# A change to a kernel

A Trainium2 kernel in raw Bass. Each change is traced through the code before it is run; then its result is given, and at the end why.

## The inputs

From the reference program:

~~~python
D_MODEL = 1024
BATCH = 1
SEQ = 256
DEPTH = 1
D_MIX = D_MODEL
D_CONV = D_MIX // 2
CONV_GROUPS = 8
CONV_GROUP_DIM = D_CONV // CONV_GROUPS
CONV_WIDTH = 3
GDN_HEADS = 4
GDN_HEAD_DIM = (D_MIX - D_CONV) // GDN_HEADS
GDN_WIDTH = GDN_HEADS * GDN_HEAD_DIM
GDN_CONV_WIDTH = 4
GDN_CHUNK = 64
D_FF = 2816
NORM_EPS = 1e-6
D_IN_PROJ = 3 * D_CONV + 4 * GDN_WIDTH + 2 * GDN_HEADS
CONV_DIM = 1024
CONV_KERNEL = 31
N_HEADS = 8
QK_NOPE_DIM = 128
QK_ROPE_DIM = 64
V_HEAD_DIM = 128
Q_LORA_RANK = 384
KV_LORA_RANK = 256
ROPE_THETA = 10000.0
Q_BLOCK = 128
D_FF_2 = 4 * D_MODEL
N_BRANCHES = 2
EPS = 1e-6
IN_WIDTHS = (2 * CONV_DIM, Q_LORA_RANK, KV_LORA_RANK, QK_ROPE_DIM, N_BRANCHES * D_MODEL)
IN_DIM = sum(IN_WIDTHS)
IN_SPLIT = tuple(int(v) for v in np.cumsum(IN_WIDTHS)[:-1])
_drawn_inputs = setup_inputs
def setup_inputs(seed=0):
    out = dict(first_inputs(seed))
    for name, value in second_inputs(seed + 1).items():
        if name != "x":
            out[name + "_2"] = value
    return out
def setup_inputs(seed=0):
    import zlib
    import numpy as np
    out = dict(_drawn_inputs(seed))
    spreads = {}
    factors = {'gdn_A_log': 3.783,
     'gdn_dt_bias': 8.0,
     'gdn_out_norm': 3.848,
     'ffn2_norm': 3.378,
     'b_ada_2': 3.886,
     'g_pre_mix_2': 7.503,
     'g_post_mix_2': 8.0,
     'g_pre_mlp_2': 8.0,
     'g_post_mlp_2': 8.0,
     'conv_b_2': 52.902,
     'conv_norm_g_2': 7.974,
     'conv_norm_b_2': 64.0,
     'q_norm_g_2': 8.0,
     'kv_norm_g_2': 8.0}
    for name, (base, spread) in spreads.items():
        noise = np.random.default_rng([zlib.crc32(name.encode()), seed]).standard_normal(out[name].shape)
        drawn = base * np.exp(spread * noise) if base else spread * noise
        out[name] = __import__('jax').numpy.asarray(drawn.astype(out[name].dtype))
    for name, factor in factors.items():
        out[name] = (out[name] * factor).astype(out[name].dtype)
    return out
~~~

## The kernel

This version passes the check below. Parts that the changes do not touch are left out, as marked.

~~~python
from contextlib import ExitStack
import numpy as np
import concourse.bass as bass
from concourse import mybir
F32 = mybir.dt.float32
F32R = mybir.dt.float32r
BF16 = mybir.dt.bfloat16
I32 = mybir.dt.int32
ACT = mybir.ActivationFunctionType
ALU = mybir.AluOpType
AX_X = mybir.AxisListType.X
P = 128
T = 256
D = 1024
KT = D // P
# ... lines 16 to 27 left out
NH = 8
NOPE = 128
ROPE = 64
# ... lines 31 to 37 left out
N_VEC = 21
ATT_SCALE = float((NOPE + ROPE) ** -0.5)
SLOTS = 3
SLAB = 2048
# ... lines 42 to 45 left out
C = {}
# ... lines 47 to 51 left out
N_CONST = _at
N_CONST_FIRST = C["swap"]
N_CONST_BOTH = C["upper"]
VECS = {}
# ... lines 56 to 61 left out
    VECS[_name] = (_g, _rows[_g])
    _rows[_g] += _n
_rows[2] = _rows[3] = 124
STAGE_ROWS = tuple(_rows)
# ... lines 66 to 129 left out
    for phase in ("attn_out", "conv_out", "w_out"):
# ... lines 131 to 157 left out
for _sem, _stages in SEQUENCES.items():
# ... lines 159 to 162 left out
PLAN = slab_plan()
# ... lines 164 to 166 left out
    FIRST.setdefault(_phase, _s)
N_SLABS = len(PLAN)
MIX_COL = [1536, 1792, 2048, 2304, 2560, 2816, -1, 512, 768, 1024, 1280, 0, 256, 3072, 3328]
KEY_BANKS, VALUE_BANKS = (0, 1, 6, 7), (4, 5, 0, 1)
MIX_AB = 6
OUT_ORDER = ((0, 0), (0, 1), (1, 0), (1, 1))
# ... lines 173 to 179 stand in the diff
    return {"uq": 3, "ukv": 2}.get(phase, 1)
def landed(s):
    return 16 * sum(slab_dmas(n) for n in range(s % SLOTS, s + 1, SLOTS))
def two_pi():
    c1 = 6.28125
    c2 = float((np.float32(2 * np.pi - c1).view(np.uint32) & np.uint32(0xFFFFF000)).view(np.float32))
# ... lines 186 to 188 left out
        self.engine, self.semaphore, self.n = engine, semaphore, 0
# ... lines 190 to 194 left out
def slab_floats(s):
    phase, step = PLAN[s]
    if phase == "mix" and step == MIX_AB:
        return KT * P
    if phase == "uq":
        return 3 * 512
    return SLAB
def two_blocks(nc, a):
    with ExitStack() as ctx:
        def sem(name):
            return ctx.enter_context(nc.semaphore(name))
        def sb(name, shape, dt=F32, where=ctx):
            return where.enter_context(nc.sbuf_tensor(name, shape, dt))
        con = sb("con", [P, N_CONST])
        raw = sb("raw", [P, SLOTS, SLAB])
        wh = sb("wh", [P, SLOTS, SLAB], F32R)
        wl = sb("wl", [P, SLOTS, SLAB], F32R)
        resid = sb("resid", [P, KT, T])
        xh = sb("xh", [P, KT, T], F32R)
        xl = sb("xl", [P, KT, T], F32R)
# ... lines 215 to 226 left out
        a_log = sb("a_log", [4, 2])
# ... lines 228 to 239 left out
        ps = [ctx.enter_context(nc.psum_tensor(f"ps{i}", [P, 512], F32)) for i in range(8)]
        def const(name, width, rows=P):
# ... lines 242 to 244 left out
        def col(name, t, rows=P):
# ... lines 246 to 265 left out
        qkv = tiles(w1(12 * T), 12)
        w_sq = w1(2048)
        sq = tiles(w_sq, KT)
# ... lines 269 to 307 left out
        stage = tiles(lt_mat[:, 0:5 * P], 5)
# ... lines 309 to 319 left out
        def S(name):
            name = SHARED.get(name, (name, 0))[0]
            if name not in named:
                named[name] = sem("s_" + name)
            return named[name]
        def at(name, count):
            return S(name), count + SHARED.get(name, (name, 0))[1]
        slot_loaded = [sem(f"slot{i}_loaded") for i in range(SLOTS)]
        high_done = sem("high_done")
        low_done = sem("low_done")
# ... lines 330 to 334 left out
        rows = {n: w.rearrange("(k p) n -> p k n", p=P) for n, w in dram.items()}
        x_rows = a["x"][0].rearrange("(k p) n -> p k n", p=P)
# ... lines 337 to 340 left out
        def _(sp):
            def slot(s, k):
                n = SLAB if k != 3 else 1536
                return raw[:, s % SLOTS, 0:n].rearrange("p (k m) -> p k m", k=k)
            def free(s):
                if not isinstance(s, int) or s >= SLOTS:
                    sp.wait_ge(low_done, s - SLOTS + 1)
            def wide(s, slot_of, w, c0):
                free(s)
                sp.dma_start(slot(slot_of, KT), rows[w][:, :, bass.ds(c0, 256)]).then_inc(slot_loaded[slot_of % SLOTS], 16)
            def deep(s, slot_of, w, step):
                free(s)
                sp.dma_start(slot(slot_of, 2), rows[w][:, bass.ds(step * 2, 2), :]).then_inc(slot_loaded[slot_of % SLOTS], 16)
            def modulation(step):
# ... lines 355 to 368 stand in the diff
                    s = s0 + 3 * start - 1
                    wide(s + i * 3, s, w_in, i * 256 + 256 * start)
                    wide(s + 1 + i * 3, s + 1, w_in, i * 256 + (D_FF + 256 * start))
                    deep(s + 2 + i * 3, s + 2, w_out, i + (start - 1))
# ... lines 373 to 379 stand in the diff
                if n == MIX_AB:
                    free(s)
                    dst = raw[:, s % SLOTS, 0:KT * P].rearrange("p (k m) -> p k m", k=KT)
                    for m, c in ((0, 3584), (32, 3588)):
                        sp.dma_start(dst[:, :, m:m + HEADS], rows["w_mix_in"][:, :, c:c + HEADS])\
                            .then_inc(slot_loaded[s % SLOTS], 16)
                else:
                    wide(s, s, "w_mix_in", c0)
# ... lines 388 to 390 left out
            for n in range(4):
                wide(FIRST["mix_out"] + n, FIRST["mix_out"] + n, "w_mix_out", 256 * n)
            ffn("ffn2", "ffn2_w_in", "ffn2_w_out", 2)
            uq = rows["w_uq_2"].rearrange("p k (h c) -> p k h c", c=NOPE + ROPE)
            ukv = rows["w_ukv_2"].rearrange("p k (h c) -> p k h c", c=2 * P)
            column = {"gate_b": ("w_in_2", 3776), "gate_a": ("w_in_2", 2752), "attn_out": ("w_attn_out_2", 0),
                      "conv_out": ("w_conv_out_2", 0), "w_out": ("w_out_2", 0)}
            for s in range(FIRST["glu"], FIRST["mlp_in"]):
                phase, n = PLAN[s]
                if phase == "glu":
                    wide(s, s, "w_in_2", 1024 * (n % 2) + 256 * (n // 2))
                elif phase in column:
# ... lines 403 to 406 left out
                elif phase == "lat":
                    free(s)
                    for m, c, width in ((0, gq + 512, 128), (128, gq + 640, ROPE), (192, gq + 640, ROPE)):
                        sp.dma_start(slot(s, KT)[:, :, m:m + width], rows["w_in_2"][:, :, c:c + width])\
                            .then_inc(slot_loaded[s % SLOTS], 16)
                elif phase == "uq":
                    free(s)
                    for k in range(3):
                        dst = slot(s, 3)[:, k, :]
                        if n < 2:
                            dst, src = dst.rearrange("p (h c) -> p h c", h=4), uq[:, k, 4 * n:4 * n + 4, 0:NOPE]
                        else:
                            dst, src = dst.rearrange("p (h c) -> p h c", h=NH), uq[:, k, :, NOPE:NOPE + ROPE]
                        sp.dma_start(dst, src).then_inc(slot_loaded[s % SLOTS], 16)
                else:
                    free(s)
                    for k in range(2):
                        dst = slot(s, 2)[:, k, :].rearrange("p (h c) -> p h c", h=NH)
                        sp.dma_start(dst, ukv[:, k, :, n * P:(n + 1) * P]).then_inc(slot_loaded[s % SLOTS], 16)
# ... lines 426 to 433 left out
            for n, (half, tk) in enumerate(OUT_ORDER):
                sp.wait_ge(*at("out_ready", n + 1))
                sp.dma_start(out_rows[:, tk, half * 512:(half + 1) * 512], upad_out[:, tk, half * 512:(half + 1) * 512])\
                    .then_inc(S("stored"), 16)
            sp.wait_ge(*at("stored", 64))
        @block.gpsimd
        def _(pool):
# ... lines 441 to 444 left out
            def modulation(step):
                flat = ada_raw[:, :, :].rearrange("p k m -> p (k m)")
                pool.wait_ge(*at("ada_loaded", step * 16 + 16))
                pool.tensor_tensor(ada_raw[:, :, :], ada_raw[:, :, :], c_act[:, :].unsqueeze(2).to_broadcast([P, KT, 256]),
                                   ALU.mult).then_inc(S("ada_part"), 1)
                pool.wait_ge(*at("ada_part", step * 3 + 1))
                pool.tensor_tensor(flat[:, 0:1024], flat[:, 0:1024], flat[:, 1024:2048], ALU.add).then_inc(S("ada_part"), 1)
                pool.wait_ge(*at("ada_part", step * 3 + 2))
                pool.tensor_tensor(flat[:, 0:512], flat[:, 0:512], flat[:, 512:1024], ALU.add).then_inc(S("ada_part"), 1)
                pool.wait_ge(*at("ada_part", step * 3 + 3))
                if not isinstance(step, int) or step:
                    pool.wait_ge(*at("ada_taken", step))
                pool.tensor_tensor(ada_sum[:, :], flat[:, 0:256], flat[:, 256:512], ALU.add).then_inc(S("ada_free"), 1)
            def squares(n, ready, dst):
                for b in range(4):
                    pool.wait_ge(*at(ready, b + 1))
# ... lines 461 to 469 stand in the diff
            for n in range(ADA_MIX - 1):
                modulation(FF_STEPS - 1 + n)
            pool.wait_ge(*at("mix_evac", 13))
            body = mpad[:, :, 2:2 + T]
            ps_(pool.tensor_tensor(body, body, cc[:, :, :], ALU.mult))
            ps_.sync()
            for k in range(3):
                for t in range(4):
                    dst = cc if k == 0 else g_row
                    ins = pool.tensor_scalar(dst[:, t, :], mpad[:, t, k:k + T], col("conv_short_w", 4 * k + t), 0.0, ALU.mult,
# ... lines 480 to 487 left out
            pool.tensor_tensor(sq[:, 4:8, :], cc[:, :, :], cc[:, :, :], ALU.mult).then_inc(S("short_sq"), 1)
            modulation(FF_STEPS + 2)
            squares("n3", "mix_resid", sq)
# ... lines 491 to 499 left out
            ang, turns, part = tap_mem[:, 0, :], tap_mem[:, 1, :], w_v[:, 0:T]
            def step(ins):
# ... lines 502 to 507 left out
            for dst, quarter, shift in ((sines, 0.0, 0.0), (cosines, 0.25, float(np.float32(np.pi / 2)))):
# ... lines 509 to 511 left out
                src = ang
                for c in (c1, c2, c3):
                    step(pool.tensor_scalar(part, turns, -c, 0.0, ALU.mult, ALU.add))
                    step(pool.tensor_tensor(dst, part, src, ALU.add))
                    src = dst
# ... lines 517 to 523 left out
            for group in POOL_TILES:
                pool.wait_ge(*at("glu", group[-1] // 2 + 1))
                sums = conv[:, group[0]:group[-1] + 1, :]
                for k in range(TAPS):
# ... lines 528 to 535 left out
                    if k:
                        ins = pool.tensor_tensor(sums, sums, tap_mem[:, :, :], ALU.add)
# ... lines 538 to 548 left out
        def _(act):
            st = Steps(act, s_astep)
            def cast(s):
                act.wait_ge(slot_loaded[s % SLOTS], landed(s))
                if s >= SLOTS:
                    act.wait_ge(taken, s - SLOTS + 1)
                n = slab_floats(s)
                act.activation(wh[:, s % SLOTS, 0:n], raw[:, s % SLOTS, 0:n], ACT.Copy).then_inc(high_done, 1)
            def cast_in_loop(s, i, per, count):
                act.wait_ge(slot_loaded[s % SLOTS], i * (16 * count) + landed(s))
                act.wait_ge(taken, i * per + (s - SLOTS + 1))
                act.activation(wh[:, s % SLOTS, :], raw[:, s % SLOTS, :], ACT.Copy).then_inc(high_done, 1)
            def norm_in(n, ready, gain):
                for t in range(KT):
                    if t % 2 == 0:
                        act.wait_ge(*at(ready, t // 2 + 1))
                    act.activation(xh[:, t, :], resid[:, t, :], ACT.Copy, scale=col(gain, t)).then_inc(S(n + "_xh"), 1)
            def root(n, src, dst, width):
                act.wait_ge(*at(n + "_stat", 1))
                act.activation(dst, src, ACT.Sqrt, scale=1.0 / width, bias=eps[0:dst.shape[0], :]).then_inc(S(n + "_std"), 1)
            def ffn(name):
# ... lines 570 to 573 left out
                def round_hidden(count):
                    act.wait_ge(*at(name + "_h", count))
                    act.activation(fh[:, :, :], pair(hid[:, 3, :]), ACT.Copy).then_inc(S(name + "_fh"), 1)
                cast(s0 + 3)
                silu(1)
                if name == "ffn1":
                    g, r = VECS["c_2"]
                    act.wait_ge(*at("vec", 2))
                    act.activation(c_act[:, :], vec[:, g * P + r:g * P + r + KT], ACT.Silu).then_inc(S("c_act"), 1)
                cast(s0 + 4)
# ... lines 584 to 586 left out
                    cast_in_loop(s + 3, i, 3, 1)
                    silu(i + 2)
                    cast_in_loop(s + 4, i, 3, 1)
                    act.wait_ge(taken, i * 3 + (s + 3))
                    round_hidden(i + 2)
                    cast_in_loop(s + 5, i, 3, 1)
# ... lines 593 to 621 stand in the diff
            ffn("ffn1")
            norm_in("n2", "ffn1_resid", "mix_norm")
            cast(FIRST["mix"] + 2)
            root("n2", ps[6][:, 0:T], std[:, :], D)
            s0 = FIRST["mix"]
            def silu_qkv(n):
                act.wait_ge(*at("conv4_done", 2 * (n + 1)))
                act.activation(qkv[:, 2 * n:2 * n + 2, :], qkv[:, 2 * n:2 * n + 2, :], ACT.Silu).then_inc(S("qkv_silu"), 1)
                if n < 4:
# ... lines 631 to 633 left out
                    act.activation(sq[:, 2 * n:2 * n + 2, :], qkv[:, 2 * n:2 * n + 2, :], ACT.Square).then_inc(S("qk_sq"), 1)
            for n in range(6):
                cast(s0 + n + 3)
                if n:
                    silu_qkv(n - 1)
            cast(s0 + 6 + 3)
            silu_qkv(5)
            root("qk", ps[0][0:8, 0:T], small[0:8, 6, :], 1)
            act.wait_ge(*at("small_loaded", 32))
# ... lines 643 to 650 left out
            for n in range(2):
                act.wait_ge(*at("g_spread", n + 1))
                act.activation(g_row[:, 2 * n:2 * n + 2, :], pair(ps[n][:, :]), ACT.Copy).then_inc(S("g_row"), 1)
# ... lines 654 to 674 left out
            with act.Fori(0, LEVELS - 1) as i:
                act.wait_ge(*at("inv_x", i * 2 + 2))
                act.activation(x_mat[:, 512:1024], ps[1][:, :], ACT.Copy).then_inc(S("inv_xa"), 1)
            act.wait_ge(*at("w_mm", 1))
            act.activation(x_mat[:, 0:512], ps[1][:, :], ACT.Copy).then_inc(S("w_t"), 1)
            root("short", ps[6][0:8, 0:T], small[0:8, 6, :], 64)
            act.wait_ge(*at("s_mm", 1))
            act.activation(state, ps[2][:, :], ACT.Copy).then_inc(S("state"), 1)
            act.wait_ge(*at("o_mm", 1))
            act.activation(o_t[:, :, 0:CH], tiles(ps[3][:, :], 4), ACT.Copy).then_inc(S("o_t"), 1)
            cast(s0 + 13 + 3)
            act.wait_ge(*at("o_mm", 2))
            act.activation(o_t[:, :, CH:2 * CH], tiles(ps[2][:, :], 4), ACT.Copy).then_inc(S("o_t"), 1)
            act.wait_ge(*at("o_t", 2))
            act.activation(sq[:, 0:4, :], o_t[:, :, :], ACT.Square).then_inc(S("o_sq"), 1)
            root("o", ps[3][0:8, 0:T], small[0:8, 6, :], DH)
            for n in range(2):
                act.wait_ge(*at("short_out", n + 1))
                act.wait_ge(taken, FIRST["mix_out"])
                act.activation(xh[:, 2 * n:2 * n + 2, :], cb[:, 2 * n:2 * n + 2, :], ACT.Copy).then_inc(S("mo_xh"), 1)
# ... lines 695 to 698 left out
            for n in range(2):
                act.wait_ge(*at("gdn_out", n + 1))
                act.activation(xh[:, 4 + 2 * n:6 + 2 * n, :], o_t[:, 2 * n:2 * n + 2, :], ACT.Copy).then_inc(S("mo_xh"), 1)
# ... lines 702 to 706 left out
            for t in range(KT):
                act.wait_ge(*at("ffn2_resid", t // 2 + 1))
                act.activation(qn[:, t, :], resid[:, t, :], ACT.Square, scale=col("final_norm", t)).then_inc(S("fg_sq"), 1)
# ... lines 710 to 712 left out
            for t in range(KT):
                act.wait_ge(*at("h_f", t + 1))
                act.activation(xh[:, t, :], kn[:, t, :], ACT.Identity, bias=ada[:, t:t + 1]).then_inc(S("h_xh"), 1)
# ... lines 716 to 727 left out
            for n in range(3):
                cast(s + n + 3)
                act.wait_ge(taken, s + n + 1)
                bank = ps[4 + n % 2]
                if n < 2:
                    act.activation(lat[:, 2 * n:2 * n + 2, :], pair(bank[:, :]), ACT.Copy).then_inc(S("lat"), 1)
                else:
                    act.activation(lat[:, 4, :], bank[:, 0:T], ACT.Copy).then_inc(S("lat"), 1)
                    act.activation(kr_raw, bank[:, T:2 * T], ACT.Copy).then_inc(S("lat"), 1)
            act.wait_ge(*at("lat", 4))
            act.activation(lat_sq, lat[:, :, :], ACT.Square).then_inc(S("lat_sq"), 1)
            def gate_logits(phase, n, bank):
# ... lines 740 to 742 left out
                act.activation(gate_mem[phase][:, 2 * n:2 * n + 2, :], pair(bank[:, :]), ACT.Copy).then_inc(S("logits"), 1)
# ... lines 744 to 747 left out
            for t in range(5):
                act.wait_ge(*at("lat_n", 1))
                gain = col("q_norm_g_2", t) if t < 3 else col("kv_norm_g_2", t - 3)
                act.activation(yh[:, t, :], lat[:, t, :], ACT.Copy, scale=gain).then_inc(S("lat_yh"), 1)
            gate_logits("gate_b", 1, ps[4])
            gate_logits("gate_b", 2, ps[5])
            for n in range(3):
# ... lines 755 to 758 left out
                for b in range(2):
                    act.activation(dst[:, 2 * b:2 * b + 2, :], pair(ps[2 * n + b][:, :]), ACT.Copy).then_inc(S("q"), 1)
# ... lines 761 to 763 left out
            for b, bank in enumerate(KEY_BANKS):
                act.activation(kn[:, 2 * b:2 * b + 2, :], pair(ps[bank][:, :]), ACT.Copy).then_inc(S("k"), 1)
# ... lines 766 to 768 left out
            for b, bank in enumerate(VALUE_BANKS):
                act.activation(v[:, b // 2, (b % 2) * 512:(b % 2 + 1) * 512], ps[bank][:, :], ACT.Copy).then_inc(S("v"), 1)
# ... lines 771 to 786 left out
            def attn_probs(h):
                act.wait_ge(*at("att_turned", h + 1))
                act.activation(prob_t[h % 2], ps[2 + h % 2][:, 0:3 * P], ACT.Copy).then_inc(S("att_pt"), 1)
            def attn_out(h):
# ... lines 791 to 793 left out
                act.activation(yh[:, h, :], ps[4 + h % 2][:, 0:T], ACT.Copy).then_inc(S("o_yh"), 1)
# ... lines 795 to 817 left out
            for t in range(KT):
# ... lines 819 to 822 left out
                act.activation(xh[:, t, :], conv[:, t, :], ACT.Copy).then_inc(S("c_xh"), 1)
# ... lines 824 to 826 left out
            for n in range(4):
                cast(FIRST["conv_out"] + n + 3)
                act.wait_ge(*at("mixed", n + 1))
                act.activation(yh[:, 2 * n:2 * n + 2, :], kn[:, 2 * n:2 * n + 2, :], ACT.Copy).then_inc(S("w_yh"), 1)
            for n in range(4):
                s = FIRST["w_out"] + n
                act.wait_ge(taken, s + 1)
                act.activation(conv[:, 2 * n:2 * n + 2, :], pair(ps[4 + n % 2][:, :]), ACT.Copy).then_inc(S("y"), 1)
# ... lines 835 to 844 left out
            for t in range(KT):
                act.wait_ge(*at("h2_f", t + 1))
                act.activation(xh[:, t, :], qn[:, t, :], ACT.Identity, bias=ada[:, 24 + t:25 + t]).then_inc(S("h2_xh"), 1)
# ... lines 848 to 860 left out
            for k in range(MLP_STEPS - SLOTS, MLP_STEPS):
                s = s0 + 2 * k - 1
                if s + 3 < N_SLABS:
                    cast(s + 3)
                act.wait_ge(taken, s + 2)
                square(k + 1)
                if s + 4 < N_SLABS:
                    cast(s + 4)
# ... lines 869 to 872 left out
            for n, (half, tk) in enumerate(OUT_ORDER):
                act.wait_ge(*at("turned", n + 1))
                act.activation(upad_out[:, tk, half * 512:(half + 1) * 512], ps[4 + n % 2 + 2 * (n // 2)][:, :], ACT.Copy)\
                    .then_inc(S("out_ready"), 1)
        @block.vector
        def _(dve):
            st = Steps(dve, s_vstep)
            def sub(s):
                n = slab_floats(s)
                dve.wait_ge(high_done, s + 1)
                dve.tensor_tensor(wl[:, s % SLOTS, 0:n], raw[:, s % SLOTS, 0:n], wh[:, s % SLOTS, 0:n].bitcast(F32),
                                  ALU.subtract).then_inc(low_done, 1)
            def sub_in_loop(s, i, per):
# ... lines 886 to 893 stand in the diff
            def inverse(n, dst, src):
                dve.wait_ge(*at(n + "_std", 1))
                dve.reciprocal(dst, src).then_inc(S(n + "_rstd"), 1)
                dve.wait_ge(*at(n + "_rstd", 1))
            def scaled(dst, bank, r=rstd):
                return dve.tensor_tensor(dst, pair(bank[:, :]), spread(r[:, :], 2), ALU.mult)
            def ffn(name, n):
# ... lines 901 to 911 left out
                def rest(count):
                    dve.wait_ge(*at(name + "_fh", count))
                    dve.tensor_tensor(fl[:, :, :], pair(hid[:, 3, :]), fh[:, :, :].bitcast(F32), ALU.subtract)\
# ... lines 915 to 917 left out
                if name == "ffn1":
                    dve.wait_ge(*at("vec_turned", 2))
                    for g in range(4):
                        ins = dve.tensor_copy(vec[:, g * P:g * P + STAGE_ROWS[g]], ps[1][:, g * P:g * P + STAGE_ROWS[g]])
# ... lines 922 to 935 left out
                    sub_in_loop(s + 5, i, 3)
                s = s0 + 3 * FF_STEPS - 1
                dve.wait_ge(taken, s + 1)
                for b in range(4):
                    dve.scalar_tensor_tensor(resid[:, 2 * b:2 * b + 2, :], pair(ps[b][:, :]), 0.5,
# ... lines 941 to 955 stand in the diff
            dve.wait_ge(*at("ffn1_resid", 4))
            dve.wait_ge(*at("vec", 2))
            norm_in("n2", "mix_norm")
            sub(FIRST["mix"] + 2)
            inverse("n2", rstd[:, :], std[:, :])
            s0 = FIRST["mix"]
            dve.wait_ge(*at("pads", 2))
            dve.wait_ge(*at("con_rest", 16))
# ... lines 964 to 967 left out
            for n in range(6):
                evac(n, qkvp[:, 2 * n:2 * n + 2, 3:3 + T])
                for k in range(4):
                    for t in (2 * n, 2 * n + 1):
                        if k == 0:
                            ins = dve.tensor_scalar(qkv[:, t, :], qkvp[:, t, 0:T], col("gdn_conv_w", t), None, ALU.mult)
                        else:
                            ins = dve.scalar_tensor_tensor(qkv[:, t, :], qkvp[:, t, k:k + T], col("gdn_conv_w", 12 * k + t),
                                                           qkv[:, t, :], ALU.mult, ALU.add)
# ... lines 977 to 982 left out
            dve.wait_ge(taken, s0 + MIX_AB + 1)
# ... lines 984 to 986 left out
            dve.wait_ge(*at("small_loaded", 32))
            dve.tensor_scalar(small[0:4, 0, :], small[0:4, 0, :], a_log[:, 1:2], None, ALU.add).then_inc(S("mix_evac"), 1)
            dve.wait_ge(*at("mix_evac", MIX_AB + 1))
# ... lines 990 to 1038 left out
            dve.tensor_tensor(cols[:, 24:28], g_row[:, :, CH - 1], cols[:, 0:4], ALU.subtract).then_inc(S("dt_diff"), 1)
# ... lines 1040 to 1053 left out
            for b in range(2):
                dve.wait_ge(*at("at_mm", b + 1))
                ins = dve.tensor_tensor(at_mat[:, b * 512:(b + 1) * 512], ps[b][:, :], dt_mat[:, b * 512:(b + 1) * 512], ALU.mult)
# ... lines 1057 to 1067 left out
            for b in range(2):
                dve.tensor_tensor(tiles(tt_mat[:, b * 512:(b + 1) * 512], 4), spread(ident, 4),
                                  tiles(b_mat[:, b * 512:(b + 1) * 512], 4), ALU.subtract).then_inc(S("inv_t"), 1)
# ... lines 1071 to 1077 left out
            def level(i, last=False):
# ... lines 1079 to 1084 left out
                for b in range(2):
                    for n, m in enumerate((t_mat, tt_mat)):
# ... lines 1087 to 1089 left out
                        dve.tensor_tensor(m[:, b * 512:(b + 1) * 512], m[:, b * 512:(b + 1) * 512], ps[2 + b + 2 * n][:, :],
                                          ALU.subtract).then_inc(S("inv_t"), 1)
# ... lines 1092 to 1101 left out
            for b in range(2):
                dve.wait_ge(*at("short_spread", b + 1))
                bank = ps[(6, 0)[b]]
                for t in (2 * b, 2 * b + 1):
                    ins = dve.scalar_tensor_tensor(cb[:, t, :], cc[:, t, :], col("conv_out_norm", t),
# ... lines 1107 to 1109 left out
            for b in range(2):
                dve.wait_ge(*at("mo_xh", b + 1))
                dve.tensor_tensor(xl[:, 2 * b:2 * b + 2, :], cb[:, 2 * b:2 * b + 2, :], xh[:, 2 * b:2 * b + 2, :].bitcast(F32),
                                  ALU.subtract).then_inc(S("mo_xl"), 1)
# ... lines 1114 to 1118 left out
                st(dve.scalar_tensor_tensor(o_t[:, 2 * b:2 * b + 2, :], o_t[:, 2 * b:2 * b + 2, :], col("gdn_out_norm", 0),
                                            pair(ps[b][:, :]), ALU.mult, ALU.mult))
# ... lines 1121 to 1123 left out
            for b in range(2):
                dve.wait_ge(*at("mo_xh", b + 3))
                dve.tensor_tensor(xl[:, 4 + 2 * b:6 + 2 * b, :], o_t[:, 2 * b:2 * b + 2, :],
                                  xh[:, 4 + 2 * b:6 + 2 * b, :].bitcast(F32), ALU.subtract).then_inc(S("mo_xl"), 1)
# ... lines 1128 to 1137 left out
            for t in range(KT):
# ... lines 1139 to 1142 left out
                dve.tensor_scalar(resid[:, t, :], resid[:, t, :], col("final_norm", t), None, ALU.mult).then_inc(S("x2_scaled"), 1)
# ... lines 1144 to 1164 left out
            for n in range(KT + 2):
# ... lines 1166 to 1172 left out
                dve.scalar_tensor_tensor(xl[:, t, :], kn[:, t, :], ada[:, t:t + 1], xh[:, t, :].bitcast(F32), ALU.add,
                                         ALU.subtract).then_inc(S("h_xl"), 1)
# ... lines 1175 to 1177 left out
            def convolve(n):
                for _ in range(min(n, len(taps_left))):
                    group, k = taps_left.pop(0)
                    for t in group:
# ... lines 1182 to 1184 left out
                        else:
                            ins = dve.scalar_tensor_tensor(conv[:, t, :], upad[:, t, k:k + T], tap(k, t), conv[:, t, :],
# ... lines 1187 to 1211 left out
            for t in range(5):
                gain = col("q_norm_g_2", t) if t < 3 else col("kv_norm_g_2", t - 3)
# ... lines 1214 to 1257 left out
            def centre():
# ... lines 1259 to 1261 left out
                for b in range(4):
                    dve.tensor_tensor(conv[:, 2 * b:2 * b + 2, :], conv[:, 2 * b:2 * b + 2, :], spread(rstd[:, :], 2),
                                      ALU.subtract).then_inc(S("ln_cen"), 1)
# ... lines 1265 to 1299 left out
            for t in range(KT):
                dve.wait_ge(*at("c_xh", t + 1))
                dve.tensor_tensor(xl[:, t, :], conv[:, t, :], xh[:, t, :].bitcast(F32), ALU.subtract).then_inc(S("c_xl"), 1)
# ... lines 1303 to 1307 left out
            def low_mixed(n):
                dve.wait_ge(*at("w_yh", n + 1))
                dve.tensor_tensor(yl[:, 2 * n:2 * n + 2, :], kn[:, 2 * n:2 * n + 2, :], yh[:, 2 * n:2 * n + 2, :].bitcast(F32),
                                  ALU.subtract).then_inc(S("w_yl"), 1)
# ... lines 1312 to 1346 left out
            for n in range(KT + 2):
# ... lines 1348 to 1354 left out
                dve.scalar_tensor_tensor(xl[:, t, :], qn[:, t, :], ada[:, 24 + t:25 + t], xh[:, t, :].bitcast(F32), ALU.add,
                                         ALU.subtract).then_inc(S("h2_xl"), 1)
# ... lines 1357 to 1384 left out
                if s + 4 < N_SLABS:
                    sub(s + 4)
            for n in range(4):
                dve.wait_ge(*at("z_sq", n + 1))
                gained(n, lambda t: ps[t // 2][:, (t % 2) * T:(t % 2 + 1) * T], 3, "z_gained")
            inverse("z", rstd[:, :], std[:, :])
# ... lines 1391 to 1405 stand in the diff
                                           skip_group_check=True)
                if inputs[-1] == KT - 1:
                    mm.then_inc(taken, 1)
            def deep(s, slab=None):
                slab = s if slab is None else slab
                pe.wait_ge(low_done, s + 1)
                h, l = (w[:, slab % SLOTS, :].rearrange("p (k m) -> p k m", k=2) for w in (wh, wl))
# ... lines 1413 to 1421 left out
            def column_sums(n, src, k_tiles, out, ready, signal=True, by_pair=False):
                pe.wait_ge(*at(*ready))
                for k in range(k_tiles):
                    if by_pair and k % 2 == 0 and k:
                        pe.wait_ge(*at(ready[0], ready[1] + k // 2))
                    mm = pe.matmul(out, ones, src(k), start=(k == 0), stop=(k == k_tiles - 1), skip_group_check=True)
                if signal:
                    mm.then_inc(S(n + "_stat"), 1)
            def one(k):
                return k + 1
            def modulate(step):
                pe.wait_ge(*at("ada_free", step + 1))
                for m in range(2):
                    mm = pe.matmul(ps[7][:, bass.ds(step * 2 + m, 1)], ada_sum[:, m * P:(m + 1) * P], ones[:, 0:1], start=True,
                                   stop=True, skip_group_check=True)
# ... lines 1437 to 1444 stand in the diff
                        rows_g = STAGE_ROWS[g]
                        mm = pe.transpose(ps[1][:, g * P:g * P + rows_g], stage[0:rows_g, g, :], ident[0:rows_g, 0:rows_g])
                    mm.then_inc(S("vec_turned"), 1)
                if prev_free:
                    pe.wait_ge(*at(*prev_free))
                wide(s0 + 1, ps[5], xh, xl)
                if name == "ffn1":
                    pe.wait_ge(*at("vec", 2))
                clear_sums()
                with pe.Fori(0, FF_STEPS - 1) as i:
                    s = s0 + 2
                    pe.wait_ge(*at(name + "_gate", i + 1))
                    wide(i * 3 + s, ps[4], xh, xl, slab=s)
                    pe.wait_ge(*at(name + "_up", i + 1))
                    wide(i * 3 + (s + 1), ps[5], xh, xl, slab=s + 1)
                    pe.wait_ge(*at(name + "_fl", i + 1))
                    deep(i * 3 + (s + 2), slab=s + 2)
                    modulate(i + (0 if name == "ffn1" else FF_STEPS - 1 + ADA_MIX))
                pe.wait_ge(*at(name + "_fl", FF_STEPS))
                deep(s0 + 3 * FF_STEPS - 1)
            pe.wait_ge(*at("con", 16))
            pe.wait_ge(*at("zero", 1))
# ... lines 1467 to 1475 stand in the diff
                                          xin[:, tk, t * P:(t + 1) * P], ident)
                mm.then_inc(S("x_turned"), 1)
            pe.wait_ge(*at("x_in", 4))
            ffn("ffn1", "n1", None)
            s0 = FIRST["mix"]
            def mix(n, **kw):
                if n >= 2:
                    pe.wait_ge(*at("mix_evac", n - 1))
                wide(s0 + n, ps[4 + n % 2], xh, xl, m_tiles=1 if n == MIX_AB else 2, **kw)
                if n in ADA_AFTER:
                    modulate(FF_STEPS - 1 + ADA_AFTER.index(n))
            column_sums("n2", lambda k: sq[:, k, :], KT, ps[6][:, 0:T], ("n2_sq", 1), by_pair=True)
            mix(0, tile_ready="n2_xl", tile_base=one)
            for n in range(1, 6):
                mix(n)
            def row_sums(n, name, tile_of, count, bank, ready):
                pe.wait_ge(*at(*ready))
                sel = const(name, 8 * count).rearrange("p (t r) -> p t r", r=8)
                for t in range(count):
                    mm = pe.matmul(bank[0:8, 0:T], sel[:, t, :], sq[:, tile_of + t, :], start=(t == 0), stop=(t == count - 1),
# ... lines 1496 to 1518 left out
            pe.wait_ge(*at("con_rest", 16))
# ... lines 1520 to 1612 left out
            for n in range(4):
                if n >= 2:
                    pe.wait_ge(*at("mix_resid", n - 1))
                wide(s_out + n, ps[5 - n % 2], xh, xl, "mo_xl" if n == 0 else None, lambda k: k // 2 + 1,
                     inputs=range(KT // 2 if n < 2 else 0, KT))
# ... lines 1618 to 1648 left out
            for n in range(3):
                s = FIRST["uq"] + n
                pe.wait_ge(low_done, s + 1)
# ... lines 1652 to 1664 left out
            pe.wait_ge(low_done, s + 1)
# ... lines 1666 to 1679 left out
            pe.wait_ge(low_done, s + 2)
# ... lines 1681 to 1690 left out
            def scores(h):
                if h >= 2:
                    pe.wait_ge(*at("att_max", h - 1))
                bank, off = ps[h % 2], ROPE * (h % 2)
# ... lines 1695 to 1708 left out
            def weigh(h):
# ... lines 1710 to 1712 left out
                bank = ps[4 + h % 2]
# ... lines 1714 to 1778 left out
            pe.wait_ge(low_done, N_SLABS)
# ... lines 1780 to 1810 left out
~~~

## The check

Each version is built for the chip and then run in the instruction-level simulator with its race detector on. The run must end, and the outputs must be finite and agree with the reference within bounds. A version can fail by a data race, a semaphore race, a deadlock, NaN or inf, wrong values, a read of memory that it has not written, or a refusal by the build. The simulator fills memory that was never written with NaN and refuses most reads of bytes that still belong to an earlier tile.

## Change 1, to the kernel above

~~~diff
--- before.py
+++ after.py
@@ -173,7 +173,7 @@
 ADA_AFTER = (4, 8, 12, 14)
 def slab_dmas(s):
     phase, step = PLAN[s]
-    if phase == "mix" and step == MIX_AB:
+    if s == 0 or phase == "mix" and step == MIX_AB:
         return 2
     if phase == "lat" and step == 2:
         return 3
@@ -355,14 +355,46 @@
                 if not isinstance(step, int) or step:
                     sp.wait_ge(*at("ada_free", step))
                 sp.dma_start(ada_raw[:, :, :], rows["w_ada_2"][:, :, bass.ds(step * 256, 256)]).then_inc(S("ada_loaded"), 16)
+            def load_vectors():
+                n_vec = 1
+                for name, (g, r) in VECS.items():
+                    src = a[name]
+                    if g == 4:
+                        continue
+                    if name == "conv_short_w" or name == "gdn_conv_w":
+                        src = src[0].rearrange("k (t p) -> (k t) p", p=P)
+                    elif name == "final_norm":
+                        src = src.rearrange("(t p) -> t p", p=P)
+                    elif name == "gdn_out_norm":
+                        src = src
+                    else:
+                        src = src.rearrange("a (t p) -> (a t) p", p=P)
+                    sp.dma_start(stage[r:r + src.shape[0], g, :], src).then_inc(S("vec_loaded"), 16)
+                    n_vec += 1
+                taps = a["conv_w_2"][0].rearrange("k (t p) -> (k t) p", p=P)
+                for g in range(2):
+                    sp.dma_start(stage[0:124, 2 + g, :], taps[g * 124:(g + 1) * 124, :]).then_inc(S("vec_loaded"), 16)
+                    n_vec += 1
+                assert n_vec == N_VEC
+                sp.dma_start(a_log[:, 0:1], a["gdn_A_log"].rearrange("a h -> h a")).then_inc(S("small_loaded"), 16)
+                sp.dma_start(a_log[:, 1:2], a["gdn_dt_bias"].rearrange("a h -> h a")).then_inc(S("small_loaded"), 16)
             def ffn(name, w_in, w_out, start):
                 s0 = FIRST[name + "_gate"]
-                wide(s0, s0, w_in, 0)
+                if name == "ffn1":
+                    for part in range(2):
+                        some = slice(4 * part, 4 * part + 4)
+                        sp.dma_start(slot(s0, KT)[:, some, :], rows[w_in][:, some, 0:256]).then_inc(slot_loaded[s0 % SLOTS], 16)
+                else:
+                    wide(s0, s0, w_in, 0)
                 wide(s0 + 1, s0 + 1, w_in, D_FF)
+                if name == "ffn1":
+                    wide(s0 + 2, s0 + 2, w_in, 256)
+                    load_vectors()
                 modulation(0 if name == "ffn1" else FF_STEPS - 1 + ADA_MIX)
                 for k in range(1, start):
                     s = s0 + 3 * k - 1
-                    wide(s, s, w_in, 256 * k)
+                    if name == "ffn2":
+                        wide(s, s, w_in, 256 * k)
                     wide(s + 1, s + 1, w_in, D_FF + 256 * k)
                     deep(s + 2, s + 2, w_out, k - 1)
                 with sp.Fori(0, FF_STEPS - start) as i:
@@ -373,7 +405,10 @@
                     modulation(i + (1 if name == "ffn1" else FF_STEPS + ADA_MIX))
                 s = s0 + 3 * FF_STEPS - 1
                 deep(s, s, w_out, FF_STEPS - 1)
-            sp.dma_start(sq.rearrange("p (a b) t -> p a (b t)", a=2), x_rows).then_inc(S("x_loaded"), 16)
+            xin = sq.rearrange("p (a b) t -> p a (b t)", a=2)
+            for b in range(4):
+                sp.dma_start(xin[:, :, 2 * b * P:(2 * b + 2) * P], x_rows[:, :, 2 * b * P:(2 * b + 2) * P])\
+                    .then_inc(S("x_loaded"), 16)
             ffn("ffn1", "ffn1_w_in", "ffn1_w_out", 2)
             for n, c0 in enumerate(MIX_COL):
                 s = FIRST["mix"] + n
@@ -461,9 +496,9 @@
                     pool.tensor_tensor(dst[:, 2 * b:2 * b + 2, :], resid[:, 2 * b:2 * b + 2, :], resid[:, 2 * b:2 * b + 2, :],
                                        ALU.mult).then_inc(S(n + "_sq"), 1)
             squares("n1", "x_in", sq)
-            pool.dma_start(con[:, N_CONST_FIRST:], a["table"][:, N_CONST_FIRST:]).then_inc(S("con_rest"), 16)
             pool.wait_ge(*at("c_act", 1))
             modulation(0)
+            pool.dma_start(con[:, N_CONST_FIRST:], a["table"][:, N_CONST_FIRST:]).then_inc(S("con_rest"), 16)
             with pool.Fori(0, FF_STEPS - 2) as i:
                 modulation(i + 1)
             squares("n2", "ffn1_resid", sq)
@@ -593,29 +628,14 @@
                 if name == "ffn2":
                     cast(s0 + 3 * FF_STEPS + 2)
             act.dma_start(con[:, 0:N_CONST_FIRST], a["table"][:, 0:N_CONST_FIRST]).then_inc(S("con"), 16)
-            n_vec = 0
-            for name, (g, r) in VECS.items():
-                src = a[name]
-                if name == "conv_short_w" or name == "gdn_conv_w":
-                    src = src[0].rearrange("k (t p) -> (k t) p", p=P)
-                elif name == "final_norm":
-                    src = src.rearrange("(t p) -> t p", p=P)
-                elif name == "gdn_out_norm":
-                    src = src
-                else:
-                    src = src.rearrange("a (t p) -> (a t) p", p=P)
-                act.dma_start(stage[r:r + src.shape[0], g, :], src).then_inc(S("gain1_loaded" if g == 4 else "vec_loaded"), 16)
-                n_vec += 1
-            taps = a["conv_w_2"][0].rearrange("k (t p) -> (k t) p", p=P)
-            for g in range(2):
-                act.dma_start(stage[0:124, 2 + g, :], taps[g * 124:(g + 1) * 124, :]).then_inc(S("vec_loaded"), 16)
-                n_vec += 1
-            assert n_vec == N_VEC
-            act.dma_start(a_log[:, 0:1], a["gdn_A_log"].rearrange("a h -> h a")).then_inc(S("small_loaded"), 16)
-            act.dma_start(a_log[:, 1:2], a["gdn_dt_bias"].rearrange("a h -> h a")).then_inc(S("small_loaded"), 16)
+            act.dma_start(stage[0:STAGE_ROWS[4], 4, :], a["ffn1_norm"].rearrange("a (t p) -> (a t) p", p=P))\
+                .then_inc(S("gain1_loaded"), 16)
             act.wait_ge(*at("vec", 1))
-            cast(0)
             norm_in("n1", "x_in", "ffn1_norm")
+            for part in range(2):
+                act.wait_ge(slot_loaded[0], 16 * (part + 1))
+                some = slice(part * SLAB // 2, (part + 1) * SLAB // 2)
+                act.activation(wh[:, 0, some], raw[:, 0, some], ACT.Copy).then_inc(S("high_part") if part == 0 else high_done, 1)
             cast(1)
             cast(2)
             root("n1", ps[6][:, 0:T], std[:, :], D)
@@ -886,8 +906,8 @@
                 dve.wait_ge(high_done, i * per + (s + 1))
                 dve.tensor_tensor(wl[:, s % SLOTS, :], raw[:, s % SLOTS, :], wh[:, s % SLOTS, :].bitcast(F32),
                                   ALU.subtract).then_inc(low_done, 1)
-            def norm_in(n, gain):
-                for t in range(KT):
+            def norm_in(n, gain, tiles_of=range(KT)):
+                for t in tiles_of:
                     dve.wait_ge(*at(n + "_xh", t + 1))
                     dve.scalar_tensor_tensor(xl[:, t, :], resid[:, t, :], col(gain, t), xh[:, t, :].bitcast(F32),
                                              ALU.mult, ALU.subtract).then_inc(S(n + "_xl"), 1)
@@ -941,15 +961,21 @@
                                              resid[:, 2 * b:2 * b + 2, :], ALU.mult, ALU.add).then_inc(S(name + "_resid"), 1)
                 if name == "ffn2":
                     sub(s + 3)
-            dve.wait_ge(*at("x_turned", 4))
             for b in range(4):
+                dve.wait_ge(*at("x_turned", b + 1))
                 dve.tensor_copy(resid[:, 2 * b:2 * b + 2, :], pair(ps[4 + b][:, :])).then_inc(S("x_in"), 1)
             dve.wait_ge(*at("vec_turned", 1))
             dve.tensor_copy(vec[:, 4 * P:], ps[0][:, 0:STAGE_ROWS[4]]).then_inc(S("vec"), 1)
-            sub(0)
             dve.wait_ge(*at("vec", 1))
             dve.wait_ge(*at("x_in", 4))
-            norm_in("n1", "ffn1_norm")
+            norm_in("n1", "ffn1_norm", range(4))
+            for part in range(2):
+                dve.wait_ge(*(at("high_part", 1) if part == 0 else (high_done, 1)))
+                some = slice(part * SLAB // 2, (part + 1) * SLAB // 2)
+                dve.tensor_tensor(wl[:, 0, some], raw[:, 0, some], wh[:, 0, some].bitcast(F32), ALU.subtract)\
+                    .then_inc(S("low_part") if part == 0 else low_done, 1)
+                if part == 0:
+                    norm_in("n1", "ffn1_norm", range(4, KT))
             sub(1)
             sub(2)
             ffn("ffn1", "n1")
@@ -1391,15 +1417,20 @@
             add_normed("x4", "z_gained")
         @block.tensor
         def _(pe):
-            def wide(s, bank, x, y, tile_ready=None, tile_base=0, slab=None, m_tiles=2, inputs=range(KT)):
+            def wide(s, bank, x, y, tile_ready=None, tile_base=0, slab=None, m_tiles=2, inputs=range(KT), first=False):
                 slab = s if slab is None else slab
-                pe.wait_ge(low_done, s + 1)
+                if first:
+                    pe.wait_ge(*at("low_part", 1))
+                else:
+                    pe.wait_ge(low_done, s + 1)
                 n = KT * P * m_tiles
                 h, l = (w[:, slab % SLOTS, 0:n].rearrange("p (k m) -> p k m", k=KT) for w in (wh, wl))
                 for m in range(m_tiles):
                     for k in inputs:
                         if tile_ready is not None and m == 0:
                             pe.wait_ge(*at(tile_ready, tile_base(k)))
+                        if first and m == 0 and k == KT // 2:
+                            pe.wait_ge(low_done, s + 1)
                         for j, (w, r) in enumerate(((h, x), (h, y), (l, x))):
                             mm = pe.matmul(bank[:, m * T:(m + 1) * T], w[:, k, m * P:(m + 1) * P], r[:, k, :],
                                            start=(m == 0 and k == 0 and j == 0), stop=(k == KT - 1 and j == 2),
@@ -1437,8 +1468,11 @@
                 mm.then_inc(S("ada_taken"), 1)
             def ffn(name, n, prev_free):
                 s0 = FIRST[name + "_gate"]
-                column_sums(n, lambda k: sq[:, k, :], KT, ps[6][:, 0:T], (n + "_sq", 1), by_pair=True)
-                wide(s0, ps[4], xh, xl, n + "_xl", one)
+                if name == "ffn2":
+                    column_sums(n, lambda k: sq[:, k, :], KT, ps[6][:, 0:T], (n + "_sq", 1), by_pair=True)
+                wide(s0, ps[4], xh, xl, n + "_xl", one, first=(name == "ffn1"))
+                if name == "ffn1":
+                    column_sums(n, lambda k: sq[:, k, :], KT, ps[6][:, 0:T], (n + "_sq", 1), by_pair=True)
                 if name == "ffn1":
                     pe.wait_ge(*at("vec_loaded", 16 * (N_VEC - 1)))
                     for g in range(4):
@@ -1467,9 +1501,9 @@
             pe.wait_ge(*at("gain1_loaded", 16))
             pe.transpose(ps[0][:, 0:STAGE_ROWS[4]], stage[0:STAGE_ROWS[4], 4, :], ident[0:STAGE_ROWS[4], 0:STAGE_ROWS[4]])\
                 .then_inc(S("vec_turned"), 1)
-            pe.wait_ge(*at("x_loaded", 16))
             xin = sq.rearrange("p (a b) t -> p a (b t)", a=2)
             for b in range(4):
+                pe.wait_ge(*at("x_loaded", 16 * (b + 1)))
                 for t in (2 * b, 2 * b + 1):
                     for tk in range(2):
                         mm = pe.transpose(ps[4 + b][:, (t % 2) * T + tk * P:(t % 2) * T + (tk + 1) * P],
~~~

### Trace

1. Hunks in order.
- `slab_dmas`: slab 0 now counts two DMAs, so `landed` for slot 0 changes.
- SP: `load_vectors` moves to the sync queue (`stage`, `a_log`, `vec_loaded`, `small_loaded`). Slab 0 comes in two halves on `slot_loaded[0]`. Slab 2 is issued early.
- SP: x arrives as four column blocks of `sq` on `x_loaded`.
- Pool: the `con_rest` DMA moves behind `modulation(0)`.
- ACT: only the `ffn1_norm` load remains. `norm_in` goes before slab 0's cast, which becomes two halves signalling `high_part` and `high_done`.
- DVE: `norm_in` takes a tile range. `x_turned` is awaited per block. Slab 0's low part is split over `low_part` and `low_done`.
- PE: `wide` gains `first`. The n1 column sums (`ps[6]`) move behind the first `wide` (`ps[4]`). `x_loaded` is awaited per block.

2. Slab counts. `landed(0)` = 32, `landed(3)` = 16*(2+1) = 48, `landed(6)` = 64. Slots 1 and 2 are unaffected. In the loop, `i * (16 * count) + landed(s)` gains the constant 16 only for slot 0, which matches the extra DMA. The totals agree.

3. Slab 2 issued early: does slot 2 get loaded twice? `wide(s0 + 2, s0 + 2, w_in, 256)` replaces k=1's `wide(s, s, w_in, 256 * k)` with s = 0+3-1 = 2, now behind `if name == "ffn2"`. `free(2)` does not wait since 2 < SLOTS. The load occurs once, with the same columns. Slab 3 still waits `low_done` >= 1. This closes.

4. Vectors. `n_vec` starts at 1 for the ACT load and the `g == 4` entry is skipped. With N_VEC = 21 the SP queue sends 20 increments of 16, and PE waits `16 * (N_VEC - 1)` = 320. That is the full total, so sharing one semaphore is harmless here. `small_loaded` is awaited at 32, also its total. The ACT source is the rearranged `ffn1_norm`, 8 rows, awaited at 16. This closes, given that group 4 holds only that vector (the builder assert checks the count).

5. Deadlock in the new order? ACT: `vec` 1, n1_xh for tiles 0..7, high half 0, high half 1, `cast(1)`, `cast(2)`, then `root`, which waits for n1_stat. DVE: four `x_in`, `vec` 1, xl tiles 0..3, low half 0 after `high_part` 1, xl tiles 4..7, low half 1 after `high_done` 1, `sub(1)`, `sub(2)`. PE: `low_part` 1, then per tile n1_xl k+1; at k=4 it waits `low_done` 1, and tile 4 follows low half 0. None of these waits on a later item of its own queue. The column sums then run and signal n1_stat. No cycle shows.

6. Halves of slab 0. `some` on [P, 8, 256] for k 0..3 is floats 0..1023, equal to `slice(0, SLAB // 2)`. PE reads `w[:, k, ...]` for k < 4 after `low_part`, and k >= 4 after `low_done`. For m = 1 both are already done. DVE's low half also follows the high half. The ranges match.

7. `ps[6]`: x block b=2 is transposed into `ps[4 + b]` = `ps[6]`. The n1 sums write it after `pe.wait_ge(*at("x_in", 4))`, so the DVE copies have finished. `ps[4]` is covered in the same way.

8. `con_rest`: the Pool DMA is later, but its users wait on `con_rest` 16. Its issue follows `c_act`, which ACT sends after `vec` 2. That chain needs only SP's vectors and PE's transposes, so it ends.

9. x in four DMAs. SP issues, back to back with no wait between them, four `sp.dma_start(xin[:, :, 2 * b * P:(2 * b + 2) * P], ...).then_inc(S("x_loaded"), 16)`. PE runs `pe.wait_ge(*at("x_loaded", 16 * (b + 1)))` for 16, 32, 48, 64. Can 16 be reached without block 0 complete? The Trainium skill's DMA page says a transfer runs on up to 16 SDMA engines that finish independently, each posting +1, and that two in-flight DMAs sharing one semaphore can pass a wait before the earlier one has landed. For a 128-partition shape k = 16. If engine 15 is late on block 0, engines 0..14 give 15 and engine 0's increment for block 1 gives 16. PE then transposes partitions of `sq` that have not landed. Issue order on SP is no order of completion. Only the wait at 64 is sound. This is a wait that different increments can meet.

10. Slab 0 has the same shape. Two DMAs on `slot_loaded[0]` are issued back to back, and ACT waits `16 * (part + 1)`, that is 16 and then 32. The wait at 16 can be met by a mixture of both halves, so `raw[:, 0, 0:1024]` may be read early. The wait at 32 is sound.

11. Does the old code lean on the same kind of wait? Elsewhere a slot's next DMA follows `low_done`, `ada_loaded`'s next follows `ada_free`, and `vec_loaded`, `small_loaded` and `stored` (64) are awaited at their totals. So the printed lines show no earlier partial wait of this kind.

12. Reuse of `sq`. `xin` aliases `sq`: row tk, block b is `sq` tile 4*tk + b. Pool's `squares("n1", "x_in", sq)` waits `x_in` b+1 and writes tiles 2b and 2b+1. Formerly DVE gave `x_in` only after `x_turned` 4, so every transpose had read `xin`. Now `x_in` 1 follows `x_turned` 1 alone. At b=0 Pool writes tiles 0 and 1. Tile 0 is block 0 and already read. Tile 1 is block 1, tk=0, which PE transposes next after `x_loaded` 32 and which SP's second DMA writes. No wait orders the Pool write after that read. At b=1 Pool writes tiles 2 and 3, blocks 2 and 3 for tk=0, with the same conflict. At b=2 and b=3 it writes tiles 4..7, the tk=1 row; tile 7 is block 3, whose transposes precede `x_turned` 4. This is a true data race, separate from step 9.

13. Weighing. Two independent faults stand. The partial waits on `x_loaded` come first: PE meets the wait at 16 before any transpose, hence before `x_turned` 1, `x_in` 1 and the Pool write of step 12. The count is ambiguous by construction with four DMAs in flight. The write over `sq` tile 1 would be the first report if the detector treated DMAs of one queue as finishing in order, which the Trainium skill denies. The forecast is a semaphore race on `x_loaded` (or `slot_loaded[0]`), with the data race on `sq` as second candidate.

Verdict before the run: it fails with a semaphore race (chance of passing: 4 in 100).

### Result

The version failed with a semaphore race.

~~~text
SemaphoreRace: PE (I-3023) waits for semaphore $109 s_x_loaded >= 16, which can be met by SP (I-52) (incremented it to 16) and also by SP (I-55) (incremented it to 64): on hardware the wait may pass after either.
~~~

## Trying a fix

Steps 9, 10 and 12 found these faults. PE's wait `s_x_loaded >= 16` is the partial wait of step 9: SP I-52 brings the count to 16, SP I-55 to 64. Each x block and each half of slab 0 is to have a count that no other DMA in flight with it raises, and Pool is to wait for all transposes before writing `sq`.

~~~diff
--- before.py
+++ after.py
@@ -174,5 +174,5 @@
 def slab_dmas(s):
     phase, step = PLAN[s]
-    if s == 0 or phase == "mix" and step == MIX_AB:
+    if phase == "mix" and step == MIX_AB:
         return 2
     if phase == "lat" and step == 2:
@@ -384,5 +384,6 @@
                     for part in range(2):
                         some = slice(4 * part, 4 * part + 4)
-                        sp.dma_start(slot(s0, KT)[:, some, :], rows[w_in][:, some, 0:256]).then_inc(slot_loaded[s0 % SLOTS], 16)
+                        sp.dma_start(slot(s0, KT)[:, some, :], rows[w_in][:, some, 0:256])\
+                            .then_inc(S("half_loaded") if part == 0 else slot_loaded[s0 % SLOTS], 16)
                 else:
                     wide(s0, s0, w_in, 0)
@@ -409,5 +410,5 @@
             for b in range(4):
                 sp.dma_start(xin[:, :, 2 * b * P:(2 * b + 2) * P], x_rows[:, :, 2 * b * P:(2 * b + 2) * P])\
-                    .then_inc(S("x_loaded"), 16)
+                    .then_inc(S(f"x_loaded{b or ''}"), 16)
             ffn("ffn1", "ffn1_w_in", "ffn1_w_out", 2)
             for n, c0 in enumerate(MIX_COL):
@@ -496,4 +497,5 @@
                     pool.tensor_tensor(dst[:, 2 * b:2 * b + 2, :], resid[:, 2 * b:2 * b + 2, :], resid[:, 2 * b:2 * b + 2, :],
                                        ALU.mult).then_inc(S(n + "_sq"), 1)
+            pool.wait_ge(*at("x_turned", 4))
             squares("n1", "x_in", sq)
             pool.wait_ge(*at("c_act", 1))
@@ -634,5 +636,5 @@
             norm_in("n1", "x_in", "ffn1_norm")
             for part in range(2):
-                act.wait_ge(slot_loaded[0], 16 * (part + 1))
+                act.wait_ge(*(at("half_loaded", 16) if part == 0 else (slot_loaded[0], 16)))
                 some = slice(part * SLAB // 2, (part + 1) * SLAB // 2)
                 act.activation(wh[:, 0, some], raw[:, 0, some], ACT.Copy).then_inc(S("high_part") if part == 0 else high_done, 1)
@@ -1504,5 +1506,5 @@
             xin = sq.rearrange("p (a b) t -> p a (b t)", a=2)
             for b in range(4):
-                pe.wait_ge(*at("x_loaded", 16 * (b + 1)))
+                pe.wait_ge(*at(f"x_loaded{b or ''}", 16))
                 for t in (2 * b, 2 * b + 1):
                     for tk in range(2):
~~~

Each x block and each half of slab 0 now has a full count of 16 that no unordered DMA can supply. Slab 0 adds one DMA to slot 0 again, so `landed(3)` is 32. `x_turned` at 4 puts Pool's squares behind every read of `xin`, without a cycle. Four more semaphores are needed, and `SHARED` hints that they may be scarce; a fault in left-out lines is the other risk. Passing is more likely than not. Chance of passing: 77 in 100.

The patched version passed the check.

The run confirms that the patched version passes; it was not run on a chip. The patch cures the shared counts and keeps all four x loads and both halves of slab 0 in flight together. Slab 0 still takes two DMAs into slot 0; only one of them now counts on `slot_loaded[0]`, which is why `landed(3)` is 32. No run tested the Pool wait or the separate semaphore for slab 0's first half alone. The Pool wait gives up the overlap of Pool's squares with the later transposes, and orders slightly more than needed: tiles 0 and 1 need only `x_turned` 2. That `SHARED` hints at scarce semaphores was a guess at left-out lines.

## Why change 1 failed

The deciding rule is on the Trainium skill's DMA page: when two DMAs in flight share one semaphore, a wait for the first one's count can pass before its data has landed, because the other's early completions fill the count. Before the change one DMA raised `x_loaded` to its total of 16, and one DMA loaded slab 0.

A chip could be harmed: the page measured stale partitions with such sharing, and here PE could transpose x that has not landed (this kernel was not run on one).

The trace in hindsight. The forecast was right. Step 9 decided it; the result settles it for `x_loaded`. Step 10's `slot_loaded[0]` was not reported, but the patch changes it too.

Step 12's second fault holds on recount for b=0 and b=1: tile 1, then tiles 2 and 3, may be written before they are read. At b=2 and b=3 the tiles have been read. No run reported it. The patched version does not have it, since Pool first waits for `x_turned` 4.

Step 1 is false in "only the `ffn1_norm` load remains": ACT also keeps its DMA of the first columns of `con`.

Step 13 is false in "PE meets the wait at 16 before any transpose": the transpose of `stage` into `ps[0]` stands before that wait; the `xin` transposes follow it.

Step 4 rested on `VECS` lines left out for which names belong to group 4.

Step 8 is false in "needs only SP's vectors and PE's transposes": DVE's copy into `vec` stands between, ACT runs `cast(s0 + 3)` and `silu(1)` before `c_act`, and Pool's `modulation(0)`, which waits for `ada_loaded`, now precedes the DMA. Its conclusion stands, since the patched version keeps this order and passes.

To carry over. When one DMA is split into several, issued with no wait between them, so that a consumer can start early, check that every wait on a shared semaphore asks for the total of the DMAs in flight, or that each piece has its own. Check also that a buffer whose reads were all finished before the first signal is not now overwritten after a partial one.
